# A change to a kernel

A Trainium2 kernel in raw Bass. Each change is traced through the code before it is run; then its result is given, and at the end why.

## The inputs

From the reference program:

~~~python
D_MODEL = 1024
BATCH = 1
SEQ = 2048
DEPTH = 1
CHUNK = 64
Q_BLOCK = 128
A_HEADS = 4
A_DH = D_MODEL // 16
B_HEADS = 8
B_DH = D_MODEL // 16
IDX_HEADS = 16
IDX_DH = 64
TOPK_MAX = 256
D_FF = 4 * D_MODEL
EPS = 1e-6
D_MIX = A_HEADS * 2 * A_DH + B_HEADS * B_DH
IN_SIZES = (A_HEADS * 2 * A_DH, A_HEADS * 2 * A_DH, A_HEADS * 2 * A_DH,
            B_HEADS * B_DH, B_DH, B_DH,
            IDX_HEADS * IDX_DH, IDX_DH, IDX_HEADS)
N_IN = sum(IN_SIZES)
kernel_name = "hybrid_diffattn_dsa_adaln_block"
_drawn_inputs = setup_inputs
def setup_inputs(seed: int = 0) -> dict:
    key = jax.random.key(seed)
    ks = jax.random.split(key, 16)
    nrm = jax.random.normal
    f32 = jnp.float32
    return {
        "x": nrm(ks[0], (BATCH, SEQ, D_MODEL), f32),
        "c": nrm(ks[1], (BATCH, D_MODEL), f32),
        "norm1_g": 1.0 + 0.02 * nrm(ks[2], (DEPTH, D_MODEL), f32),
        "norm2_g": 1.0 + 0.02 * nrm(ks[3], (DEPTH, D_MODEL), f32),
        "w_ada": nrm(ks[4], (DEPTH, D_MODEL, 6 * D_MODEL), f32) * D_MODEL ** -0.5,
        "b_ada": 0.02 * nrm(ks[5], (DEPTH, 6 * D_MODEL), f32),
        "w_in": nrm(ks[6], (DEPTH, D_MODEL, N_IN), f32) * D_MODEL ** -0.5,
        "lam_q1": 0.1 * nrm(ks[7], (DEPTH, A_DH), f32),
        "lam_k1": 0.1 * nrm(ks[8], (DEPTH, A_DH), f32),
        "lam_q2": 0.1 * nrm(ks[9], (DEPTH, A_DH), f32),
        "lam_k2": 0.1 * nrm(ks[10], (DEPTH, A_DH), f32),
        "subln_g": 1.0 + 0.02 * nrm(ks[11], (DEPTH, 2 * A_DH), f32),
        "w_out": nrm(ks[12], (DEPTH, D_MIX, D_MODEL), f32) * D_MIX ** -0.5,
        "w_ff1": nrm(ks[13], (DEPTH, D_MODEL, D_FF), f32) * D_MODEL ** -0.5,
        "w_ff2": nrm(ks[14], (DEPTH, D_FF, D_MODEL), f32) * D_FF ** -0.5,
        "final_g": 1.0 + 0.02 * nrm(ks[15], (D_MODEL,), f32),
    }
def setup_inputs(seed=0):
    import zlib
    import numpy as np
    out = dict(_drawn_inputs(seed))
    spreads = {}
    factors = {'norm2_g': 10.555,
     'lam_q1': 37.576,
     'lam_k1': 59.432,
     'lam_q2': 33.307,
     'lam_k2': 53.107,
     'subln_g': 7.725,
     'final_g': 7.947}
    for name, (base, spread) in spreads.items():
        noise = np.random.default_rng([zlib.crc32(name.encode()), seed]).standard_normal(out[name].shape)
        drawn = base * np.exp(spread * noise) if base else spread * noise
        out[name] = __import__('jax').numpy.asarray(drawn.astype(out[name].dtype))
    for name, factor in factors.items():
        out[name] = (out[name] * factor).astype(out[name].dtype)
    return out
~~~

## The kernel

This version passes the check below. Parts that the changes do not touch are left out, as marked.

~~~python
import math
from contextlib import ExitStack
import concourse.bass as bass
from concourse import mybir
F32 = mybir.dt.float32
F32R = mybir.dt.float32r
I32 = mybir.dt.int32
U8 = mybir.dt.uint8
I8 = mybir.dt.int8
ALU = mybir.AluOpType
ACT = mybir.ActivationFunctionType
AX = mybir.AxisListType
P = 128
SEQ = 2048
DM = 1024
KT = DM // P
FF = 4 * DM
NB = SEQ // P
GT = 512
NG = SEQ // GT
DH = 64
A_HEADS, B_HEADS, I_HEADS = 4, 8, 16
N_IN = 3280
CT = (N_IN + P - 1) // P
LAST_COLS = N_IN - (CT - 1) * P
R_AQ, R_AK, R_AV, R_BQ, R_BK, R_BV, R_IQ, R_IK, R_IW = 0, 512, 1024, 1536, 2048, 2112, 2176, 3200, 3264
TOPK = min(256, SEQ // 4)
EPS = 1e-6
LAM_INIT = 0.8 - 0.6 * math.exp(0.0)
BIG = 1e30
SLOPE_A = [2.0 ** (-8.0 * (h + 1) / A_HEADS) for h in range(A_HEADS)]
SLOPE_B = [2.0 ** (-8.0 * (h + 1) / B_HEADS) for h in range(B_HEADS)]
# ... lines 33 to 35 left out
SCH = 1024
QU = 3
TR = 3
PT = 3
LATENCY, SLACK = 0.1, 0.3
EARLY, LEAD = 0.3, -1.5
INDEX_TILES = list(range(R_IQ // P, CT))
SPLIT = 12
def bc(ap, n=P):
    return ap.partition_broadcast(n)
class Scratch:
    def __init__(self, nc):
# ... lines 48 to 51 left out
        self.gates = t("gates", [2, DM])
        self.mix = t("mix", [SEQ, DM])
        self.av = t("av", [A_HEADS * 2 * DH, SEQ])
        self.masks = nc.dram_tensor("dram_masks", [NB, P, SEQ], U8, kind="Internal").ap()
        self.ranks = t("ranks", [NB - SPLIT, P, SEQ])
        self.x1 = t("x1", [SEQ, DM])
        self.h2 = t("h2", [SEQ, DM])
        self.aop = t("aop", [7, FF // 2, SEQ // 2])
        self.w2_sums = t("w2_sums", [2, FF // 2, DM // 2])
class Keep:
    def __init__(self, nc, ctx):
        def sb(name, shape, dt=F32):
            return ctx.enter_context(nc.sbuf_tensor(name, shape, dt))
# ... lines 65 to 195 stand in the diff
    order += [(i, g) for i in range(EARLY, NI) for g in range(NG)]
    through = [1 + max(n for n, (i, _) in enumerate(order) if i == tile) for tile in range(NI)]
    with ExitStack() as ctx:
        def sb(name, shape, dt=F32):
# ... lines 200 to 206 stand in the diff
        u = sb("u", [P, 2, GT])
        w_raw = sb("w_raw", [P, KT, P])
        w_hi = sb("w_hi", [P, WS, KT, P], F32R)
        w_lo = sb("w_lo", [P, WS, KT, P], F32R)
        ev_hi = sb("ev_hi", [P, EV, GT], F32R)
# ... lines 212 to 218 stand in the diff
        s_std = sem("s_std")
        s_rstd = sem("s_rstd")
        s_xn = sem("s_x_normed")
        s_tp = sem("s_x_transposed")
# ... lines 223 to 225 left out
        s_w = sem("s_w_in")
        s_whi = sem("s_w_hi")
        s_wlo = sem("s_w_lo")
        s_mm = sem("s_products")
        s_ehi = sem("s_evac_hi")
# ... lines 231 to 259 stand in the diff
                    act.wait_ge(s_w, 16 * (i + 1))
                    if i >= WS:
                        act.wait_ge(s_mm, through[i - WS])
                    nc.scalar.activation(w_hi[:, i % WS], w_raw[:], ACT.Copy).then_inc(s_whi, 1)
                def evac(n):
                    act.wait_ge(s_mm, n + 1)
                    if n >= EV:
# ... lines 267 to 282 stand in the diff
                    nc.scalar.activation(rstd[:, cols], rstd[:, cols], ACT.Sqrt).then_inc(s_std, 1)
                def first_parts(g):
                    for k in range(KT):
                        if g and k == KT // 2:
# ... lines 287 to 292 stand in the diff
                first_parts(0)
                for g in range(1, NG):
                    norms(g)
                    evac(2 * g - 2)
                    first_parts(g)
                split_w(EARLY)
                for n in range(EARLY * NG - 2, len(order)):
                    evac(n)
                    i, g = order[n]
                    if i >= EARLY and g == 0 and i + 1 < NI:
                        split_w(i + 1)
            @block.vector
            def _(dve):
                def split_w(i):
                    dve.wait_ge(s_whi, i + 1)
                    nc.vector.tensor_tensor(w_lo[:, i % WS], w_raw[:], w_hi[:, i % WS].bitcast(F32),
                                            ALU.subtract).then_inc(s_wlo, 1)
# ... lines 310 to 320 stand in the diff
                    nc.vector.tensor_scalar(rstd[:, cols], ss[:, cols], 1.0 / DM, EPS, ALU.mult, ALU.add).then_inc(s_var, 1)
                    dve.wait_ge(s_std, g + 1)
# ... lines 323 to 329 stand in the diff
                        n = g * KT + k
                        if g and k == KT // 2:
                            evac(2 * g - 1)
                        if k < KT:
# ... lines 334 to 337 left out
                            nc.vector.tensor_scalar(u[:, k % 2, :], tps[:, k % 4, :], keep.cols[:, 0, k:k + 1],
                                                    keep.cols[:, 1, k:k + 1], ALU.mult, ALU.add).then_inc(s_u, 1)
                        if k:
# ... lines 341 to 349 stand in the diff
                    evac(2 * g - 2)
                    activations(g)
                split_w(EARLY)
                dve.wait_ge(s_sc, 2)
                for n in range(EARLY * NG - 2, len(order)):
                    evac(n)
# ... lines 356 to 370 stand in the diff
                def turn(g, part):
                    pe.wait_ge(s_xn, TG * (g + 1))
                    for k in range(part * KT // 2, (part + 1) * KT // 2):
                        n = g * KT + k
                        if n >= 4:
# ... lines 376 to 387 stand in the diff
                        if g + 1 < NG:
                            turn(g + 1, i)
                    else:
                        pe.wait_ge(s_wlo, i + 1)
                        unit(n, i, g)
REST_TILES = list(range(INDEX_TILES[0]))
FULL_TILES = range(R_AV // P, R_AV // P + 4)
IQU = 2
class Step:
    def __init__(self, kind, engine, cost, key, after=(), **fields):
        self.kind, self.engine, self.cost, self.key = kind, engine, cost, key
        self.after, self.end, self.of = list(after), None, None
        self.block, self.k, self.head, self.c = (fields.get(x) for x in ("block", "k", "head", "c"))
        self.width, self.unit, self.r, self.on_act = (fields.get(x) for x in ("width", "unit", "r", "on_act"))
        self.n, self.tile, self.g, self.part = (fields.get(x) for x in ("n", "tile", "g", "part"))
        self.chunks, self.last, self.marks, self.n_lo = fields.get("chunks"), fields.get("last"), None, None
def indexing_streams():
# ... lines 405 to 409 left out
    for k, b in enumerate(range(2, NB)):
# ... lines 411 to 429 left out
        last = put(chain, Step("start", "DVE", 2.2 + 1.1 * size, k + 1, [add], block=b, k=k, n=n))
        for r in range(TOPK_ROUNDS):
            on_act = r % 8 != 7
            where = k + 1 + 0.5 * r / TOPK_ROUNDS
            last = put(chain, Step("count", "ACT" if on_act else "DVE", (0.5 if on_act else 0.2) + (0.86 if on_act else 1.08) * size,
                                   where, [last], block=b, k=k, r=r, on_act=on_act))
            last = put(chain, Step("judge", "DVE", 0.4, where, [last], block=b, k=k, r=r, on_act=on_act,
                                   last=(r + 1) % 8 == 7))
# ... lines 438 to 440 left out
    for i, tile in enumerate(REST_TILES):
        before = [units[4 * (i - 1) - 1]] if i >= 2 else []
        split = put("split", Step("split", "ACT", 1.05, 100 + i - 1.5, before, tile=tile, n=i))
        lo = put("lo", Step("lo", "DVE", 1.25, 100 + i - 1.5, [split], tile=tile, n=i))
        for g in range(NG):
# ... lines 446 to 448 left out
            for k in range(KT):
                mm = put("mm", Step("mm", "PE", 0.68, where + k / 40, [lo] + ([units[m - 4].of] if m >= 4 else []),
# ... lines 451 to 460 left out
def indexing_plan():
    streams = indexing_streams()
    plan, at = [], {name: 0 for name in streams}
# ... lines 464 to 467 left out
        after = list(job.after)
# ... lines 469 to 494 left out
        _, name, job, begin = best
# ... lines 496 to 508 left out
def indexing(nc, keep, scr, w_in, ht_hi, ht_lo):
    w_view = w_in[0].rearrange("(k p) e -> p k e", p=P)
# ... lines 511 to 518 left out
    with ExitStack() as ctx:
        def sb(name, shape, dt=F32):
            return ctx.enter_context(nc.sbuf_tensor(name, shape, dt))
        def sem(name):
            return ctx.enter_context(nc.semaphore(name))
# ... lines 524 to 535 left out
        ev_hi = sb("r_ev_hi", [P, 2, GT], F32R)
        ev_lo = sb("r_ev_lo", [P, 2, GT], F32R)
        scale = sb("r_scale", [P, len(REST_TILES)])
        steps = sb("steps", [P, 2, TOPK_ROUNDS])
        tk = sb("tk", [P, 2, 8])
        sps = ctx.enter_context(nc.psum_tensor("isps", [P, 2, SCH], F32))
        ps = ctx.enter_context(nc.psum_tensor("r_ps", [P, 4, GT], F32))
        s_k = sem("s_ki_in")
        s_iwt = sem("s_iw_in")
        s_id = sem("s_ident_r")
# ... lines 546 to 550 left out
        s_acc = sem("s_index_summed")
# ... lines 552 to 556 left out
        s_v = sem("s_dve_chain2")
        s_w = sem("s_rest_w_in")
        s_whi = sem("s_rest_w_hi")
        s_wlo = sem("s_rest_w_lo")
        s_mm = sem("s_rest_products")
        s_ehi = sem("s_rest_evac_hi")
        s_elo = sem("s_rest_evac_lo")
        s_st = [sem(f"s_rest_stored{n}") for n in range(2)]
        s_sc = sem("s_rest_scales")
        TK_NT, TK_N, TK_G, TK_R, TK_LO, TK_HI, TK_NEED, TK_T = range(8)
        with nc.Block() as block:
            @block.sync
            def _(sp):
                def load_unit(n):
                    b, head, _ = units[n]
                    if n >= IQU:
                        sp.wait_ge(s_qk, units[n - IQU][2])
                    row = R_IQ + head * DH
                    for dst, src in ((q_hi, scr.proj_hi), (q_lo, scr.proj_lo)):
                        view = src[row:row + 2 * DH, b * P:(b + 1) * P].rearrange("(m p) q -> p m q", p=DH)
                        for r in range(2):
                            sp.dma_start(dst[r * DH:(r + 1) * DH, n % IQU].bitcast(F32), view).then_inc(s_q[n % IQU], 16)
                load_unit(0)
                for r, src in enumerate((scr.proj_hi, scr.proj_lo)):
                    sp.dma_start(ki[r * DH:(r + 1) * DH].bitcast(F32), src[R_IK:R_IK + DH, :]).then_inc(s_k, 16)
                for dst, src in ((w_hi, scr.proj_hi), (w_lo, scr.proj_lo)):
                    sp.dma_start(dst[0:I_HEADS].rearrange("h s k c -> h (s k c)").bitcast(F32),
                                 src[R_IW:R_IW + I_HEADS, :]).then_inc(s_iwt, 16)
                for n in range(1, len(units)):
                    load_unit(n)
            @block.gpsimd
            def _(pool):
                def load_w(i):
                    tile = REST_TILES[i]
                    if i:
                        pool.wait_ge(s_wlo, i)
                    pool.dma_start(w_raw[:], w_view[:, :, tile * P:(tile + 1) * P]).then_inc(s_w, 16)
# ... lines 594 to 713 left out
                def then(ins):
                    step[0] += 1
                    ins.then_inc(s_v, 1)
                    dve.wait_ge(s_v, step[0])
# ... lines 718 to 812 left out
    TG = GT // P
    with ExitStack() as ctx:
        def sb(name, shape, dt=F32):
            return ctx.enter_context(nc.sbuf_tensor(name, shape, dt))
        def sem(name):
            return ctx.enter_context(nc.semaphore(name))
# ... lines 819 to 821 left out
        ps = ctx.enter_context(nc.psum_tensor("v_psum", [P, 4, GT], F32))
        ps2 = ctx.enter_context(nc.psum_tensor("w_psum", [P, 4, GT], F32))
        s_in = [sem(f"s_v_in{n}") for n in range(2)]
        s_id = sem("s_ident_r")
        s_mm = sem("s_v_mm")
# ... lines 827 to 830 left out
            def _(sp):
                for g in range(NG):
                    if g >= 2:
                        sp.wait_ge(s_mm, (g - 1) * TG)
                    tok = slice(g * GT, (g + 1) * GT)
                    sp.dma_start(av[:, g % 2], scr.av[:, tok].rearrange("(c p) t -> p c t", p=P)).then_inc(s_in[g % 2], 16)
                    for part, src in enumerate((scr.proj_hi, scr.proj_lo)):
                        sp.dma_start(bv[:, g % 2, part].bitcast(F32), src[R_BV:R_BV + DH, tok]).then_inc(s_in[g % 2], 16)
            @block.scalar
            def _(act):
                nc.scalar.activation(ident_r[:], keep.ident[0:DH, 0:DH], ACT.Copy).then_inc(s_id, 1)
                for n in range(NB):
                    act.wait_ge(s_mm, n + 1)
                    nc.scalar.activation(va[:, n, :], ps[:, n % 4, :], ACT.Copy).then_inc(s_va, 1)
            @block.vector
            def _(dve):
                for n in range(NB):
                    dve.wait_ge(s_mm, n + 1)
                    nc.vector.tensor_copy(vb[:, n, :], ps2[:, n % 4, 0:DH]).then_inc(s_vb, 1)
            @block.tensor
            def _(pe):
                pe.wait_ge(s_id, 1)
                for n in range(NB):
                    g, t = n // TG, n % TG
                    if t == 0:
                        pe.wait_ge(s_in[g % 2], 48 * (g // 2 + 1))
                    if n >= 4:
                        pe.wait_ge(s_va, n - 3)
                        pe.wait_ge(s_vb, n - 3)
                    tok = slice(t * P, (t + 1) * P)
                    for c in range(4):
                        nc.tensor.transpose(ps[:, n % 4, c * P:(c + 1) * P], av[:, g % 2, c, tok], keep.ident[:])
                    for part in range(2):
                        mm = nc.tensor.matmul(ps2[:, n % 4, 0:DH], bv[:, g % 2, part, tok], ident_r[:],
                                              start=part == 0, stop=part == 1)
                    mm.then_inc(s_mm, 1)
# ... lines 867 to 870 left out
        def sb(name, shape, dt=F32):
            return ctx.enter_context(nc.sbuf_tensor(name, shape, dt))
        def sem(name):
            return ctx.enter_context(nc.semaphore(name))
        def there(tile, least=0):
            return not isinstance(tile, int) or least <= tile < NB
        def steps(eng, step, weights=None):
# ... lines 878 to 890 left out
        gcol = sb("gcol", [P, 2])
# ... lines 892 to 896 left out
        junk = sb("junk2", [P, DM])
# ... lines 898 to 904 left out
        s_c = sem("s_const_in")
        s_gc = sem("s_head_gains")
        s_g1 = sem("s_gate_in")
        s_w = [sem(f"s_wo_in{n}") for n in range(2)]
        s_wh = sem("s_wo_hi")
        s_wl = sem("s_wo_lo")
        s_in = [sem(f"s_mix_in{n}") for n in range(2)]
# ... lines 912 to 971 left out
            def _(act):
                def weights():
                    for k in range(KT):
                        act.wait_ge(s_w[k // 4], 64)
                        nc.scalar.activation(wo_hi[:, k, :], wo_raw[:, k, :], ACT.Copy).then_inc(s_wh, 1)
                act.wait_ge(s_gc, 1)
                def step(t, slot):
                    other = 1 - slot
                    if there(t + 1):
                        act.wait_ge(s_mt, t + 2)
                        if there(t - 1):
                            act.wait_ge(s_o, t)
                        nc.scalar.activation(mt_hi[:, other, 0:4], mps[:, 0:512].rearrange("p (k t) -> p k t", k=4),
                                             ACT.Copy, scale=gcol[:, 1:2])
                        nc.scalar.activation(mt_hi[:, other, 4:KT], mps[:, 512:DM].rearrange("p (k t) -> p k t", k=4),
                                             ACT.Copy).then_inc(s_mh, 1)
                    if there(t - 1):
                        act.wait_ge(s_x1, t)
                        nc.scalar.activation(junk[:], x1[:, other], ACT.Square, accum_out=ss[:, 0:1]).then_inc(s_ss, 1)
                        act.wait_ge(s_var, t)
                        nc.scalar.activation(ss[:, 2:3], ss[:, 1:2], ACT.Sqrt).then_inc(s_std, 1)
                    if there(t + 2):
                        act.wait_ge(s_hs, t + 3)
                        for h in range(4):
                            q = nc.scalar.activation(junk[:, h * P:(h + 1) * P], mix[:, slot, h * P:(h + 1) * P],
                                                     ACT.Square, scale=st[:, 1, h:h + 1], accum_out=st[:, 4, h:h + 1])
                        q.then_inc(s_sq, 1)
                        act.wait_ge(s_q, t + 3)
                        nc.scalar.activation(st[:, 6:8, :], st[:, 4:6, :], ACT.Sqrt).then_inc(s_r, 1)
                steps(act, step, weights)
# ... lines 1002 to 1015 left out
                    def then(ins):
                        n[0] += 1
                        ins.then_inc(s_vm, 1)
                        dve.wait_ge(s_vm, (t + 2) * HEAD_OPS + n[0])
# ... lines 1020 to 1123 left out
    KH = KT // 2
# ... lines 1125 to 1132 left out
        def sb(name, shape, dt=F32):
            return ctx.enter_context(nc.sbuf_tensor(name, shape, dt))
        def sem(name):
            return ctx.enter_context(nc.semaphore(name))
# ... lines 1137 to 1162 left out
        ps = ctx.enter_context(nc.psum_tensor("m_ps", [P, 8, GT], F32))
# ... lines 1164 to 1607 left out
                def then(ins):
                    step[0] += 1
                    ins.then_inc(c_ts, 1)
                    dve.wait_ge(c_ts, step[0])
# ... lines 1612 to 1784 left out
    def __init__(self, kind, engine, cost, key, group=None, after=(), score=None, **fields):
        self.kind, self.engine, self.cost, self.key, self.group = kind, engine, cost, key, group
        self.after, self.score, self.end = list(after), score, None
        self.n = self.relu = self.turn = self.read = self.marks = self.n_unit = None
        self.what, self.block, self.head = fields.get("what"), fields.get("block"), fields.get("head")
        self.m, self.c, self.chunks = fields.get("m"), fields.get("c"), fields.get("chunks")
        self.width, self.last, self.unit = fields.get("width"), fields.get("last"), fields.get("unit")
# ... lines 1792 to 1797 left out
        self.block, self.g, self.n, self.sparse, self.heads, self.tiles = block, g, n, g >= 2, [], block + 1
# ... lines 1799 to 1815 left out
    kept, last = {}, None
    for i in range(SPLIT, NB):
        length, size, where = P * (i + 1), P * (i + 1) / SCH, 6 * i - 18.0
        last = add("fetch", Job("fetch", "Q", 5.0, where, None, [last] if last else [], block=i, length=length))
        last = add("search", Job("start", "DVE", 2.2 + 1.1 * size, where, None, [last], block=i, length=length))
# ... lines 1821 to 1827 left out
        last = add("search", Job("mask", "DVE", 1.2 + 6.6 * size, where, None,
                                 [last] + ([kept[i - 1]] if i > SPLIT else []), block=i, length=length))
# ... lines 1830 to 1913 left out
    at = {name: 0 for name in streams}
# ... lines 1915 to 1919 left out
        after = list(job.after)
# ... lines 1921 to 1958 left out
        _, name, job, begin = best
# ... lines 1960 to 2006 left out
def attention(nc, keep, scr, va, vb, spent):
# ... lines 2008 to 2018 left out
    with ExitStack() as ctx:
        def sb(name, shape, dt=F32):
            return ctx.enter_context(nc.sbuf_tensor(name, shape, dt))
        def sem(name):
            return ctx.enter_context(nc.semaphore(name))
# ... lines 2024 to 2034 left out
        bias = sb("bias", [P, 2, SEQ])
# ... lines 2036 to 2052 left out
        s_exp = sem("s_exps")
# ... lines 2054 to 2063 left out
        s_v = sem("s_dve_chain2")
        s_io = sem("s_iota")
        s_id = sem("s_stacked")
# ... lines 2067 to 2071 left out
        TK_NT, TK_N, TK_G, TK_R, TK_LO, TK_HI, TK_NEED, TK_T = range(8)
        with nc.Block() as block:
# ... lines 2074 to 2272 left out
            def _(dve):
# ... lines 2274 to 2278 left out
                def then(ins):
                    dve.wait_ge(s_v, mark(ins))
# ... lines 2281 to 2288 left out
                for job in plan:
# ... lines 2290 to 2309 left out
                    elif job.kind == "count" and not job.on_act:
                        dve.wait_ge(s_thr, job.marks)
                        nc.vector.tensor_scalar(tie[:, 0:job.length], rank[:, 0:job.length], col(TK_T), None,
                                                ALU.is_ge, ALU.add, accum_out=col(TK_N)).then_inc(s_cnt, 1)
                    elif job.kind == "judge":
# ... lines 2315 to 2321 left out
                        if job.last:
                            then(ins)
                            ins = nc.vector.tensor_scalar(col(TK_T), col(TK_NT), -1.0, None, ALU.mult)
                        ins.then_inc(s_thr, 1)
                    elif job.kind == "mask":
# ... lines 2327 to 2336 left out
                        then(nc.vector.tensor_scalar(under, row, col(TK_HI), None, ALU.is_le, ALU.add,
                                                     accum_out=col(TK_N)))
# ... lines 2339 to 2345 left out
                        nc.vector.tensor_tensor(under, under, tied, ALU.subtract).then_inc(s_mask, 1)
# ... lines 2347 to 2355 left out
                    elif job.kind == "read":
# ... lines 2357 to 2372 left out
                        nc.vector.tensor_tensor_reduce(out=row[:, job.c * SCH:job.c * SCH + job.width],
                                                       in0=sps[:, job.score.n % 2, 0:job.width], in1=add, scale=1.0,
                                                       scalar=-3e38, op0=ALU.add, op1=ALU.max,
                                                       accum_out=st[:, job.c:job.c + 1]).then_inc(s_sf, 1)
# ... lines 2377 to 2383 left out
                    elif job.kind == "combine":
                        dve.wait_ge(s_exp, job.hm + 2)
                        a, b, r = job.hm % 8, (job.hm + 1) % 8, job.head % 8
                        then(nc.vector.reciprocal(fac[:, 0:1], stat[:, b, 3:4]))
                        then(nc.vector.tensor_scalar(fac[:, 1:2], stat[:, a, 3:4], fac[:, 0:1], keep.neg_lam[:],
                                                     ALU.mult, ALU.mult))
                        nc.vector.reciprocal(rinv[:, r:r + 1], stat[:, a, 3:4]).then_inc(s_rinv, 1)
# ... lines 2391 to 2395 left out
                    elif job.kind == "sums":
                        dve.wait_ge(s_exp, job.hm + 2)
                        a, r = job.hm % 8, job.head % 8
                        nc.vector.reciprocal(rinv[:, r:r + 2], stat[:, a:a + 2, 3]).then_inc(s_rinv, 1)
def hybrid_block(nc, x, c, norm1_g, norm2_g, w_ada, b_ada, w_in, lam_q1, lam_k1, lam_q2, lam_k2,
                 subln_g, w_out, w_ff1, w_ff2, final_g, out):
    scr = Scratch(nc)
# ... lines 2403 to 2413 stand in the diff
            va = inner.enter_context(nc.sbuf_tensor("va", [P, NB, 512], F32))
            vb = inner.enter_context(nc.sbuf_tensor("vb", [P, NB, DH], F32))
            values(nc, keep, scr, va, vb)
            attention(nc, keep, scr, va, vb, spent)
        output(nc, keep, scr, x, subln_g, w_out)
        mlp(nc, keep, scr, w_ff1, w_ff2, final_g, out)
_INS = ["x", "c", "norm1_g", "norm2_g", "w_ada", "b_ada", "w_in", "lam_q1", "lam_k1", "lam_q2", "lam_k2",
# ... lines 2421 to 2435 left out
~~~

## The check

Each version is built for the chip and then run in the instruction-level simulator with its race detector on. The run must end, and the outputs must be finite and agree with the reference within bounds. A version can fail by a data race, a semaphore race, a deadlock, NaN or inf, wrong values, a read of memory that it has not written, or a refusal by the build. The simulator fills memory that was never written with NaN and refuses most reads of bytes that still belong to an earlier tile.

## Change 1, to the kernel above

~~~diff
--- before.py
+++ after.py
@@ -65,131 +65,21 @@
         self.ident = sb("ident", [P, P])
         self.cols = sb("cols", [P, 4, KT])
         self.neg_lam = sb("neg_lam", [P, 1])
-def modulation(nc, keep, scr, c, norm1_g, norm2_g, w_ada, b_ada, lam_q1, lam_k1, lam_q2, lam_k2):
+def index_projection(nc, keep, scr, x, w_in, ht_hi, ht_lo, xt_first, c, norm1_g, norm2_g, w_ada, b_ada,
+                     lam_q1, lam_k1, lam_q2, lam_k2):
     EC = 6 * DM // GT
-    w_view = w_ada[0].rearrange("(p k) e -> p k e", k=KT)
-    with ExitStack() as ctx:
-        def sb(name, shape, dt=F32):
-            return ctx.enter_context(nc.sbuf_tensor(name, shape, dt))
-        def sem(name):
-            return ctx.enter_context(nc.semaphore(name))
-        WB = 3
-        w = sb("ada_w", [P, WB, KT, GT])
-        bias = sb("ada_bias", [P, 6 * DM])
-        mod = sb("ada_mod", [P, 6, DM])
-        gn = sb("ada_gn", [P, 2, DM])
-        rows = sb("ada_rows", [P, 2, DM])
-        ccol = sb("ccol", [P, KT])
-        ecol = sb("ecol", [P, KT])
-        cond = sb("cond", [P, KT])
-        ones = sb("ones", [P, P])
-        condb = sb("condb", [P, KT, P])
-        lamt = sb("lamt", [P, 4, DH])
-        lamj = sb("lamj", [P, DH])
-        lams = sb("lams", [P, 4])
-        acc = ctx.enter_context(nc.psum_tensor("ada_psum", [P, 4, GT], F32))
-        cps = ctx.enter_context(nc.psum_tensor("col_psum", [P, GT], F32))
-        s_in = sem("s_small_in")
-        s_gain = sem("s_bias_in")
-        s_w = [sem(f"s_ada_w{n}") for n in range(WB)]
-        s_exp = sem("s_c_exp")
-        s_cond = sem("s_cond")
-        s_mm = sem("s_ada_mm")
-        s_mod = sem("s_ada_mod")
-        s_rows = sem("s_ada_rows")
-        s_cps = sem("s_cols_mm")
-        s_lam = sem("s_lam")
-        s_v = sem("s_dve_step")
-        s_id = sem("s_ident")
-        s_gate = sem("s_gate_out")
-        s_keep = sem("s_keep")
-        with nc.Block() as block:
-            @block.sync
-            def _(sp):
-                sp.dma_start(ccol[:], c.rearrange("o (p k) -> p (o k)", k=KT)).then_inc(s_in, 16)
-                for n, x in enumerate((lam_q1, lam_k1, lam_q2, lam_k2)):
-                    sp.dma_start(lamt[:, n, :], bc(x[0])).then_inc(s_in, 16)
-                for e in range(EC):
-                    if e >= WB:
-                        sp.wait_ge(s_mm, e - WB + 1)
-                    sp.dma_start(w[:, e % WB], w_view[:, :, e * GT:(e + 1) * GT]).then_inc(s_w[e % WB], 16)
-                    if e == 1:
-                        sp.dma_start(bias[:], bc(b_ada[0])).then_inc(s_gain, 16)
-                        sp.dma_start(gn[:, 0, :], bc(norm1_g[0])).then_inc(s_gain, 16)
-                        sp.dma_start(gn[:, 1, :], bc(norm2_g[0])).then_inc(s_gain, 16)
-                sp.wait_ge(s_mod, EC)
-                sp.dma_start(scr.gates[0:1, :], mod[0:1, 2, :]).then_inc(s_gate, 16)
-                sp.dma_start(scr.gates[1:2, :], mod[0:1, 5, :]).then_inc(s_gate, 16)
-                sp.wait_ge(s_gate, 32)
-            @block.gpsimd
-            def _(pool):
-                nc.gpsimd.memset(keep.ident[:], 0.0).then_inc(s_id, 1)
-                pool.wait_ge(s_id, 1)
-                nc.gpsimd.affine_select(out=keep.ident[:], in_=keep.ident[:], compare_op=ALU.not_equal,
-                                        fill=1.0, base=0, pattern=[[-1, P]], channel_multiplier=1).then_inc(s_id, 1)
-            @block.scalar
-            def _(act):
-                act.wait_ge(s_in, 16 * 5)
-                nc.scalar.activation(ecol[:], ccol[:], ACT.Exp, scale=-1.0).then_inc(s_exp, 1)
-                act.wait_ge(s_lam, 2)
-                nc.scalar.activation(lams[:, 2:4], lams[:, 0:2], ACT.Exp).then_inc(s_exp, 1)
-            @block.vector
-            def _(dve):
-                step = [0]
-                def then(ins):
-                    step[0] += 1
-                    ins.then_inc(s_v, 1)
-                    dve.wait_ge(s_v, step[0])
-                nc.vector.memset(ones[:], 1.0)
-                dve.wait_ge(s_exp, 1)
-                then(nc.vector.tensor_scalar(ecol[:], ecol[:], 1.0, None, ALU.add))
-                then(nc.vector.reciprocal(ecol[:], ecol[:]))
-                then(nc.vector.tensor_tensor(cond[:], ccol[:], ecol[:], ALU.mult))
-                for k in range(KT):
-                    last = nc.vector.tensor_scalar(condb[:, k, :], ones[:], cond[:, k:k + 1], None, ALU.mult)
-                last.then_inc(s_cond, 1)
-                for n in range(2):
-                    nc.vector.tensor_tensor_reduce(out=lamj[:], in0=lamt[:, 2 * n, :], in1=lamt[:, 2 * n + 1, :],
-                                                   scale=1.0, scalar=0.0, op0=ALU.mult, op1=ALU.add,
-                                                   accum_out=lams[:, n:n + 1]).then_inc(s_lam, 1)
-                    dve.wait_ge(s_lam, n + 1)
-                dve.wait_ge(s_exp, 2)
-                nc.vector.scalar_tensor_tensor(out=keep.neg_lam[:], in0=lams[:, 3:4], scalar=-LAM_INIT,
-                                               in1=lams[:, 2:3], op0=ALU.add, op1=ALU.subtract).then_inc(s_keep, 1)
-                dve.wait_ge(s_gain, 16 * 3)
-                for e in range(EC):
-                    dve.wait_ge(s_mm, e + 1)
-                    nc.vector.tensor_tensor(mod[:, e // 2, (e % 2) * GT:(e % 2 + 1) * GT], acc[:, e % 4, :],
-                                            bias[:, e * GT:(e + 1) * GT], ALU.add).then_inc(s_mod, 1)
-                dve.wait_ge(s_mod, EC)
-                for n, m in enumerate((1, 4)):
-                    nc.vector.scalar_tensor_tensor(out=rows[:, n, :], in0=mod[:, m, :], scalar=1.0, in1=gn[:, n, :],
-                                                   op0=ALU.add, op1=ALU.mult).then_inc(s_rows, 1)
-                dve.wait_ge(s_cps, 1)
-                nc.vector.tensor_copy(keep.cols[:], cps[:, 0:4 * KT].rearrange("p (a k) -> p a k", a=4)).then_inc(s_keep, 1)
-            @block.tensor
-            def _(pe):
-                pe.wait_ge(s_cond, 1)
-                for e in range(EC):
-                    pe.wait_ge(s_w[e % WB], 16 * (e // WB + 1))
-                    if e >= 4:
-                        pe.wait_ge(s_mod, e - 3)
-                    for k in range(KT):
-                        mm = nc.tensor.matmul(acc[:, e % 4, :], condb[:, k, :], w[:, e % WB, k, :],
-                                              start=(k == 0), stop=(k == KT - 1))
-                    mm.then_inc(s_mm, 1)
-                pe.wait_ge(s_rows, 2)
-                for a, row in enumerate((rows[0:1, 0, :], mod[0:1, 0, :], rows[0:1, 1, :], mod[0:1, 3, :])):
-                    for k in range(KT):
-                        mm = nc.tensor.matmul(cps[:, a * KT + k:a * KT + k + 1], row[:, k * P:(k + 1) * P],
-                                              ones[0:1, 0:1], start=True, stop=True)
-                mm.then_inc(s_cps, 1)
-def index_projection(nc, keep, scr, x, w_in, ht_hi, ht_lo):
+    FIRST_CHUNKS = (2, 3, 0, 1)
+    CHUNKS = FIRST_CHUNKS + tuple(range(4, EC))
+    KH = KT // 2
+    B_SH1, B_SC1, B_G1, B_SH2, B_SC2, B_G2 = range(0, 6 * KT, KT)
+    VEC, TURNED = 64, 256
+    ada_view = w_ada[0].rearrange("(p k) e -> p k e", k=KT)
     w_view = w_in[0].rearrange("(k p) e -> p k e", p=P)
     x_view = x[0].rearrange("(g t p) d -> g p t d", p=P, t=GT // P)
     TG = GT // P
     EV = 2
-    WS = 3
+    WS = 2
+    PB = 3
     EARLY = 2
     NI = len(INDEX_TILES)
     order = [(i, g) for g in range(NG) for i in range(EARLY)]
@@ -200,7 +90,21 @@
             return ctx.enter_context(nc.sbuf_tensor(name, shape, dt))
         def sem(name):
             return ctx.enter_context(nc.semaphore(name))
-        xt = sb("xt", [P, 2, TG, DM])
+        xt_second = sb("xt", [P, TG, DM])
+        ada = sb("ada_w", [P, 2, KH, GT])
+        acc = sb("ada_sums", [P, 2, GT])
+        vec = sb("ada_vectors", [P, P])
+        vcol = sb("ada_vector_cols", [P, P])
+        mcol = sb("ada_cols", [P, KT])
+        gcol = sb("gate_cols", [P, P])
+        grow = sb("gate_rows", [2 * KT, P])
+        ccol = sb("ccol", [P, KT])
+        ecol = sb("ecol", [P, KT])
+        cond = sb("cond", [P, KT])
+        ones = sb("ones", [P, 2])
+        lamt = sb("lamt", [P, 4, DH])
+        lamj = sb("lamj", [P, DH])
+        lams = sb("lams", [P, 4])
         junk = sb("junk", [P, DM], mybir.dt.bfloat16)
         ss = sb("ss", [P, NB])
         rstd = sb("rstd", [P, NB])
@@ -212,7 +116,8 @@
         ev_lo = sb("ev_lo", [P, EV, GT], F32R)
         scale = sb("scale", [P, 1])
         tps = ctx.enter_context(nc.psum_tensor("tps", [P, 4, GT], F32))
-        ps = ctx.enter_context(nc.psum_tensor("ps", [P, 4, GT], F32))
+        ps = ctx.enter_context(nc.psum_tensor("ps", [P, PB, GT], F32))
+        cps = ctx.enter_context(nc.psum_tensor("col_psum", [P, GT], F32))
         s_x = [sem(f"s_x_in_{n}") for n in range(2)]
         s_ss = sem("s_sum_squares")
         s_var = sem("s_variance")
@@ -231,29 +136,93 @@
         s_elo = sem("s_evac_lo")
         s_st = [sem(f"s_stored{n}") for n in range(EV)]
         s_sc = sem("s_scales")
+        s_c = sem("s_c_in")
+        s_lin = sem("s_lam_in")
+        s_vec = sem("s_vectors_in")
+        s_exp = sem("s_c_exp")
+        s_lam = sem("s_lam")
+        s_id = sem("s_ident")
+        s_ones = sem("s_ones")
+        s_ada = [sem(f"s_ada_in{n}") for n in range(2)]
+        s_rest = [sem(f"s_ada_rest_in{n}") for n in range(2)]
+        s_acc = sem("s_ada_summed")
+        s_col = sem("s_ada_cols")
+        s_vt = sem("s_vectors_turned")
+        s_v = sem("s_dve_step")
+        s_cols = sem("s_norm1_cols")
+        s_gc = sem("s_gate_cols")
+        s_gt = sem("s_gates_turned")
+        s_gr = sem("s_gate_rows")
+        s_gate = sem("s_gate_out")
+        def xt(g):
+            return xt_second if g % 2 else xt_first
+        def ada_after(n):
+            i = (n - EARLY * NG) // 3
+            return len(FIRST_CHUNKS) + i if n >= EARLY * NG and (n - EARLY * NG) % 3 == 0 and i < EC - 4 else None
         with nc.Block() as block:
             @block.gpsimd
             def _(pool):
-                for i, tile in enumerate(INDEX_TILES):
+                def load_w(i):
+                    tile = INDEX_TILES[i]
                     cols = LAST_COLS if tile == CT - 1 else P
                     if i:
                         pool.wait_ge(s_wlo, i)
                     pool.dma_start(w_raw[:, :, 0:cols], w_view[:, :, tile * P:tile * P + cols]).then_inc(s_w, 16)
+                def load_ada(at):
+                    for h in range(2):
+                        pool.wait_ge(s_acc, KT * (at - 1) + KH * (h + 1))
+                        e = CHUNKS[at]
+                        pool.dma_start(ada[:, h], ada_view[:, h * KH:(h + 1) * KH, e * GT:(e + 1) * GT]).then_inc(s_rest[h], 16)
+                nc.gpsimd.memset(keep.ident[:], 0.0).then_inc(s_id, 1)
+                pool.wait_ge(s_id, 1)
+                nc.gpsimd.affine_select(out=keep.ident[:], in_=keep.ident[:], compare_op=ALU.not_equal,
+                                        fill=1.0, base=0, pattern=[[-1, P]], channel_multiplier=1).then_inc(s_id, 1)
+                pool.dma_start(vec[0:6 * KT, :], b_ada[0].rearrange("(a b) -> a b", b=P)).then_inc(s_vec, 16)
+                pool.dma_start(vec[6 * KT:7 * KT, :], norm1_g[0].rearrange("(a b) -> a b", b=P)).then_inc(s_vec, 16)
+                pool.dma_start(vec[7 * KT:8 * KT, :], norm2_g[0].rearrange("(a b) -> a b", b=P)).then_inc(s_vec, 16)
+                load_w(0)
+                for n, v in enumerate((lam_q1, lam_k1, lam_q2, lam_k2)):
+                    pool.dma_start(lamt[:, n, :], bc(v[0])).then_inc(s_lin, 16)
+                load_w(1)
+                load_w(2)
+                load_ada(4)
+                load_w(3)
+                load_w(4)
+                load_ada(5)
+                load_ada(6)
+                load_w(5)
+                load_ada(7)
+                load_w(6)
+                load_ada(8)
+                load_w(7)
+                load_ada(9)
+                load_ada(10)
+                load_w(8)
+                load_ada(11)
             @block.sync
             def _(sp):
-                for g in range(2):
-                    sp.dma_start(xt[:, g], x_view[g]).then_inc(s_x[g], 16)
+                sp.dma_start(ccol[:], c.rearrange("o (p k) -> p (o k)", k=KT)).then_inc(s_c, 16)
+                sp.dma_start(xt(0)[:], x_view[0]).then_inc(s_x[0], 16)
+                for at, e in enumerate(FIRST_CHUNKS):
+                    for h in range(2):
+                        if at:
+                            sp.wait_ge(s_acc, KT * (at - 1) + KH * (h + 1))
+                        sp.dma_start(ada[:, h], ada_view[:, h * KH:(h + 1) * KH, e * GT:(e + 1) * GT]).then_inc(s_ada[h], 16)
+                sp.dma_start(xt(1)[:], x_view[1]).then_inc(s_x[1], 16)
                 for n, (i, g) in enumerate(order):
                     if n % EARLY == 0 and n // EARLY + 2 < NG:
                         sp.wait_ge(s_tp, KT * (n // EARLY + 1))
-                        sp.dma_start(xt[:, n // EARLY % 2], x_view[n // EARLY + 2]).then_inc(s_x[n // EARLY % 2], 16)
+                        sp.dma_start(xt(n // EARLY)[:], x_view[n // EARLY + 2]).then_inc(s_x[n // EARLY % 2], 16)
                     sp.wait_ge(s_elo, n + 1)
                     row = INDEX_TILES[i] * P
                     for part, dst in ((ev_hi, scr.proj_hi), (ev_lo, scr.proj_lo)):
                         sp.dma_start(dst[row:row + P, g * GT:(g + 1) * GT],
                                      part[:, n % EV, :].bitcast(F32)).then_inc(s_st[n % EV], 16)
+                sp.wait_ge(s_gr, 1)
+                sp.dma_start(scr.gates.rearrange("n (k p) -> (n k) p", p=P), grow[:]).then_inc(s_gate, 16)
                 for slot in range(EV):
                     sp.wait_ge(s_st[slot], 32 * (len(order) // EV))
+                sp.wait_ge(s_gate, 16)
             @block.scalar
             def _(act):
                 def split_w(i):
@@ -267,16 +236,16 @@
                         act.wait_ge(s_st[n % EV], 32 * (n // EV))
                     if order[n][0] == NI - 1:
                         act.wait_ge(s_sc, 2)
-                        e = nc.scalar.activation(ev_hi[:, n % EV, :], ps[:, n % 4, :], ACT.Copy, scale=scale[:])
+                        e = nc.scalar.activation(ev_hi[:, n % EV, :], ps[:, n % PB, :], ACT.Copy, scale=scale[:])
                     else:
-                        e = nc.scalar.activation(ev_hi[:, n % EV, :], ps[:, n % 4, :], ACT.Copy)
+                        e = nc.scalar.activation(ev_hi[:, n % EV, :], ps[:, n % PB, :], ACT.Copy)
                     e.then_inc(s_ehi, 1)
                 def norms(g):
                     act.wait_ge(s_x[g % 2], 16 * (g // 2 + 1))
                     for t in range(TG):
                         if g or t:
                             act.wait_ge(s_ss, g * TG + t)
-                        nc.scalar.activation(junk[:], xt[:, g % 2, t, :], ACT.Square,
+                        nc.scalar.activation(junk[:], xt(g)[:, t, :], ACT.Square,
                                              accum_out=ss[:, g * TG + t:g * TG + t + 1]).then_inc(s_ss, 1)
                     act.wait_ge(s_var, g + 1)
                     cols = slice(g * TG, (g + 1) * TG)
@@ -287,6 +256,10 @@
                             evac(2 * g - 1)
                         act.wait_ge(s_u, g * KT + k + 1)
                         nc.scalar.activation(ht_hi[:, g, k, :], u[:, k % 2, :], ACT.Copy).then_inc(s_hh, 1)
+                act.wait_ge(s_c, 16)
+                nc.scalar.activation(ecol[:], ccol[:], ACT.Exp, scale=-1.0).then_inc(s_exp, 1)
+                act.wait_ge(s_lam, 2)
+                nc.scalar.activation(lams[:, 2:4], lams[:, 0:2], ACT.Exp).then_inc(s_exp, 1)
                 norms(0)
                 for i in range(EARLY):
                     split_w(i)
@@ -310,11 +283,57 @@
                 def evac(n):
                     dve.wait_ge(s_ehi, n + 1)
                     by = scale[:] if order[n][0] == NI - 1 else 1.0
-                    nc.vector.scalar_tensor_tensor(out=ev_lo[:, n % EV, :], in0=ps[:, n % 4, :], scalar=by,
+                    nc.vector.scalar_tensor_tensor(out=ev_lo[:, n % EV, :], in0=ps[:, n % PB, :], scalar=by,
                                                    in1=ev_hi[:, n % EV, :].bitcast(F32),
                                                    op0=ALU.mult, op1=ALU.subtract).then_inc(s_elo, 1)
+                    if ada_after(n) is not None:
+                        for h in range(2):
+                            ada_sums(ada_after(n), h)
+                step = [0]
+                def then(ins):
+                    step[0] += 1
+                    ins.then_inc(s_v, 1)
+                    dve.wait_ge(s_v, step[0])
+                def ada_sums(at, h):
+                    if at < 4:
+                        dve.wait_ge(s_ada[h], 16 * (at + 1))
+                    else:
+                        dve.wait_ge(s_rest[h], 16 * (at - 3))
+                    if h == 0 and at >= 2:
+                        dve.wait_ge(s_col, at - 1)
+                    for k in range(h * KH, (h + 1) * KH):
+                        if k == 0:
+                            ins = nc.vector.tensor_scalar(acc[:, at % 2, :], ada[:, h, k % KH, :], cond[:, k:k + 1], None,
+                                                          ALU.mult)
+                        else:
+                            dve.wait_ge(s_acc, KT * at + k)
+                            ins = nc.vector.scalar_tensor_tensor(out=acc[:, at % 2, :], in0=ada[:, h, k % KH, :],
+                                                                 scalar=cond[:, k:k + 1], in1=acc[:, at % 2, :],
+                                                                 op0=ALU.mult, op1=ALU.add)
+                        ins.then_inc(s_acc, 1)
+                def sums_of(block, dst):
+                    return nc.vector.tensor_tensor(dst, cps[:, block:block + KT], vcol[:, block:block + KT], ALU.add)
+                def norm_cols(n, scale_block, shift_block, done):
+                    dve.wait_ge(s_col, done)
+                    then(sums_of(scale_block, mcol[:]))
+                    nc.vector.scalar_tensor_tensor(out=keep.cols[:, 2 * n, :], in0=mcol[:], scalar=1.0,
+                                                   in1=vcol[:, (6 + n) * KT:(7 + n) * KT], op0=ALU.add, op1=ALU.mult)
+                    return sums_of(shift_block, keep.cols[:, 2 * n + 1, :])
+                nc.vector.memset(ones[:], 1.0).then_inc(s_ones, 1)
+                nc.vector.memset(vec[DH:P, :], 0.0).then_inc(s_ones, 1)
+                nc.vector.memset(gcol[:], 0.0).then_inc(s_ones, 1)
                 nc.vector.memset(scale[0:DH], 1.0).then_inc(s_sc, 1)
                 nc.vector.memset(scale[DH:P], IW_SCALE).then_inc(s_sc, 1)
+                dve.wait_ge(s_exp, 1)
+                then(nc.vector.tensor_scalar(ecol[:], ecol[:], 1.0, None, ALU.add))
+                then(nc.vector.reciprocal(ecol[:], ecol[:]))
+                then(nc.vector.tensor_tensor(cond[:], ccol[:], ecol[:], ALU.mult))
+                dve.wait_ge(s_lin, 64)
+                for n in range(2):
+                    nc.vector.tensor_tensor_reduce(out=lamj[:], in0=lamt[:, 2 * n, :], in1=lamt[:, 2 * n + 1, :],
+                                                   scale=1.0, scalar=0.0, op0=ALU.mult, op1=ALU.add,
+                                                   accum_out=lams[:, n:n + 1]).then_inc(s_lam, 1)
+                    dve.wait_ge(s_lam, n + 1)
                 def norms(g):
                     cols = slice(g * TG, (g + 1) * TG)
                     dve.wait_ge(s_ss, (g + 1) * TG)
@@ -323,7 +342,7 @@
                     nc.vector.reciprocal(rstd[:, cols], rstd[:, cols]).then_inc(s_rstd, 1)
                     dve.wait_ge(s_rstd, g + 1)
                     for t in range(TG):
-                        nc.vector.tensor_scalar(xt[:, g % 2, t, :], xt[:, g % 2, t, :],
+                        nc.vector.tensor_scalar(xt(g)[:, t, :], xt(g)[:, t, :],
                                                 rstd[:, g * TG + t:g * TG + t + 1], None, ALU.mult).then_inc(s_xn, 1)
                 def activations(g):
                     for k in range(KT + 1):
@@ -341,9 +360,22 @@
                             dve.wait_ge(s_hh, n)
                             nc.vector.tensor_tensor(ht_lo[:, g, k - 1, :], u[:, (k - 1) % 2, :],
                                                     ht_hi[:, g, k - 1, :].bitcast(F32), ALU.subtract).then_inc(s_hl, 1)
+                dve.wait_ge(s_vt, 1)
+                nc.vector.tensor_copy(vcol[:], cps[:, VEC:VEC + P])
+                for h in range(2):
+                    ada_sums(0, h)
+                dve.wait_ge(s_exp, 2)
+                nc.vector.scalar_tensor_tensor(out=keep.neg_lam[:], in0=lams[:, 3:4], scalar=-LAM_INIT,
+                                               in1=lams[:, 2:3], op0=ALU.add, op1=ALU.subtract)
+                ada_sums(1, 0)
                 norms(0)
+                ada_sums(1, 1)
                 for i in range(EARLY):
                     split_w(i)
+                for at in range(2, 4):
+                    for h in range(2):
+                        ada_sums(at, h)
+                then(norm_cols(0, B_SC1, B_SH1, 4))
                 activations(0)
                 for g in range(1, NG):
                     norms(g)
@@ -356,15 +388,21 @@
                     i, g = order[n]
                     if i >= EARLY and g == 0 and i + 1 < NI:
                         split_w(i + 1)
+                    if n == len(order) - 3:
+                        norm_cols(1, B_SC2, B_SH2, EC)
+                        sums_of(B_G1, gcol[:, 0:KT])
+                        sums_of(B_G2, gcol[:, KT:2 * KT]).then_inc(s_gc, 1)
+                        dve.wait_ge(s_gt, 1)
+                        nc.vector.tensor_copy(grow[:], cps[0:2 * KT, TURNED:TURNED + P]).then_inc(s_gr, 1)
             @block.tensor
             def _(pe):
                 def unit(n, i, g):
-                    if n >= 4:
-                        pe.wait_ge(s_elo, n - 3)
+                    if n >= PB:
+                        pe.wait_ge(s_elo, n - PB + 1)
                     m = 0
                     for k in range(KT):
                         for a, b in ((w_hi, ht_hi), (w_hi, ht_lo), (w_lo, ht_hi)):
-                            mm = nc.tensor.matmul(ps[:, n % 4, :], a[:, i % WS, k, :], b[:, g, k, :],
+                            mm = nc.tensor.matmul(ps[:, n % PB, :], a[:, i % WS, k, :], b[:, g, k, :],
                                                   start=(m == 0), stop=(m == 3 * KT - 1))
                             m += 1
                     mm.then_inc(s_mm, 1)
@@ -376,12 +414,32 @@
                             pe.wait_ge(s_u, n - 3)
                         for t in range(TG):
                             tr = nc.tensor.transpose(tps[:, k % 4, t * P:(t + 1) * P],
-                                                     xt[:, g % 2, t, k * P:(k + 1) * P], keep.ident[:])
+                                                     xt(g)[:, t, k * P:(k + 1) * P], keep.ident[:])
                         tr.then_inc(s_tp, 1)
+                def columns(at):
+                    pe.wait_ge(s_acc, KT * (at + 1))
+                    for j in range(GT // P):
+                        col = CHUNKS[at] * (GT // P) + j
+                        mm = nc.tensor.matmul(cps[:, col:col + 1], acc[:, at % 2, j * P:(j + 1) * P], ones[:, 0:1],
+                                              start=True, stop=True)
+                    mm.then_inc(s_col, 1)
+                pe.wait_ge(s_id, 2)
+                pe.wait_ge(s_vec, 48)
+                pe.wait_ge(s_ones, 3)
+                nc.tensor.matmul(cps[:, VEC:VEC + P], vec[:], keep.ident[:], start=True, stop=True).then_inc(s_vt, 1)
+                columns(0)
                 turn(0, 0)
+                for at in range(1, 4):
+                    columns(at)
                 turn(0, 1)
                 pe.wait_ge(s_wlo, EARLY)
                 for n, (i, g) in enumerate(order):
+                    if ada_after(n - 2) is not None:
+                        columns(ada_after(n - 2))
+                    if n == len(order) - 1:
+                        pe.wait_ge(s_gc, 1)
+                        nc.tensor.matmul(cps[:, TURNED:TURNED + P], gcol[:], keep.ident[:], start=True,
+                                         stop=True).then_inc(s_gt, 1)
                     if i < EARLY:
                         pe.wait_ge(s_hl, KT * (g + 1))
                         unit(n, i, g)
@@ -2403,11 +2461,14 @@
     with ExitStack() as ctx:
         keep = Keep(nc, ctx)
         first = nc.free_semaphores[0]
-        modulation(nc, keep, scr, c, norm1_g, norm2_g, w_ada, b_ada, lam_q1, lam_k1, lam_q2, lam_k2)
+        with ExitStack() as over:
+            over.enter_context(nc.sbuf_tensor("before_last_group", [P, (NG - 1) * KT, GT], F32))
+            xt_first = over.enter_context(nc.sbuf_tensor("xt_first", [P, GT // P, DM], F32))
         with ExitStack() as inner:
             ht_hi = inner.enter_context(nc.sbuf_tensor("ht_hi", [P, NG, KT, GT], F32R))
             ht_lo = inner.enter_context(nc.sbuf_tensor("ht_lo", [P, NG, KT, GT], F32R))
-            index_projection(nc, keep, scr, x, w_in, ht_hi, ht_lo)
+            index_projection(nc, keep, scr, x, w_in, ht_hi, ht_lo, xt_first, c, norm1_g, norm2_g, w_ada, b_ada,
+                             lam_q1, lam_k1, lam_q2, lam_k2)
             indexing(nc, keep, scr, w_in, ht_hi, ht_lo)
         spent = range(first, nc.free_semaphores[0])
         with ExitStack() as inner:
~~~

### Trace

1. Hunks in order.
- `modulation` is removed and folded into `index_projection`; `WS` 3→2, `PB = 3`, `CHUNKS = (2,3,0,1,4..11)`, `VEC, TURNED = 64, 256`.
- SBUF: `xt` becomes `xt_second` plus `xt_first`; new `ada`, `acc`, `vec`, `vcol`, `mcol`, `gcol`, `grow` and the small tensors.
- PSUM: `ps` has 3 banks, `cps` 1, `tps` 4.
- New semaphores `s_c` … `s_gate`; helpers `xt`, `ada_after`.
- Pool: ident, `vec` and `lamt` loads, `load_w`, `load_ada`. SP: `ccol`, first four `ada` chunks, gate store.
- ACT: `n % PB`, two `Exp`.
- DVE: `ada_sums`, `sums_of`, `norm_cols`, memsets, `vcol` copy, `neg_lam`, gate columns.
- PE: `n % PB`, `columns`, matmuls with `vec` and `gcol`.
- Top level: `xt_first` is allocated, freed, then passed on.

2. Counts. `CT = 26`, `INDEX_TILES = 17..25`, `NI = 9`, `len(order) = 8 + 28 = 36`. `ada_after` is set at n = 8, 11, …, 29 and gives at = 4..11. `load_w(0..8)` covers all nine tiles. PSUM takes 4 + 3 + 1 = 8 banks, exactly the number per partition.

3. `xt_first` aliasing. `before_last_group` is 24 × 512 × 4 = 49152 bytes and `xt_first` 16384, so with allocation in order it lies on `ht_hi[:, 3]`. Is it still read when ACT writes `ht_hi[:, 3]`? The last read is `turn(2, ·)`. ACT's write waits `s_u ≥ 25`, after the DVE read of `tps` for group 3, whose transposes follow `turn(2)` on PE. The `s_tp` wait in `activations` lies in left-out lines 334 to 337. The later readers use the name `ht_hi`, written by ACT first. The Trainium skill does not say how a freed tensor is treated; no finding rests on it.

4. `ada` reload. SP at = 1, h = 0 waits `s_acc ≥ 4`, the four readers of half 0 at chunk 0; h = 1 waits 8. Pool at = 4 waits 28 and 32; at = 11 waits 84 and 88. Each equals the end of the previous chunk's half. DVE waits `s_ada[h] ≥ 16(at+1)` or `s_rest[h] ≥ 16(at−3)`, one DMA in flight per semaphore.

5. `acc` slots. At at = 2, h = 0 DVE waits `s_col ≥ 1`, so `columns(0)` has read slot 0. The chain waits `s_acc ≥ 8·at + k` before each add. `columns(at)` waits `8(at+1)`. Both directions are closed by those lines.

6. Progress with `WS = 2`. ACT `split_w(2)` waits `s_mm ≥ through[0] = 7`. PE unit 6 needs `s_hl ≥ 32` and `s_elo ≥ 4`, then `turn` is finished; ACT has issued `first_parts(3)` and `evac(4)`, `evac(5)` before. Pool: `load_w(4)` waits `s_wlo ≥ 4` (DVE at n = 8, after `ada_sums(4)`, loaded earlier). `load_ada(6)` needs `ada_sums(5)` at n = 11, before `load_w(5)` is needed at n = 16. `columns(4)` runs at PE n = 10 and needs only DVE `evac(8)`. At the start, PE `turn(0, 0)` waits `s_xn`, produced by DVE `norms(0)` before `ada_sums(2)` needs anything beyond `s_col ≥ 1`. At the end, DVE n = 33 waits `s_col ≥ 12` (PE n = 31), then `s_gt`; PE unit 34 needs `s_elo ≥ 32`, already given, and then the `gcol` matmul runs. No cycle appears.

7. `ps` with three banks. Unit 3 waits `s_elo ≥ 1`, unit 35 waits 33; each is the last reader of bank `n % 3`, and DVE's read follows ACT's through `s_ehi`. Ordered.

8. `vec`. DMAs fill rows 0..63, `memset(vec[DH:P])` rows 64..127; PE waits `s_vec ≥ 48`, `s_ones ≥ 3`. The product is `vec.T`, so `vcol[:, 0:48]` is the bias in columns and 48..63 the gains. Chunk e writes `cps` columns 4e..4e+3, matching blocks of 8. The indices agree with the removed code.

9. The `cps` bank at the start. PE issues the `vec` matmul (`then_inc(s_vt, 1)`), then `columns(0)`, which waits `s_acc ≥ 8` and writes `cps[:, 8:12]`. DVE waits `s_vt ≥ 1` and issues `nc.vector.tensor_copy(vcol[:], cps[:, VEC:VEC + P])` with no increment of its own. Does anything put the end of that read before PE's writes into the same bank? Only the increments of the later `ada_sums(0, ·)` instructions on DVE. The columns are disjoint, but the Trainium skill (PSUM — Partial Sum Buffer) states that two engines collide per bank and quadrant whatever the address. Eight instructions on a FIFO queue lie between; the order rests on a later instruction's completion covering an earlier read. This one is left as a weaker doubt.

10. `vcol` read after write on DVE. The copy carries no increment. First reader: `sums_of(scale_block, mcol[:])` in `norm_cols(0, …)`, after many `s_acc` waits on later DVE instructions. The Trainium skill (VectorE: DVE Perf Modes) says a same-engine read after write needs a semaphore or an intervening op; intervening ops with waits exist here. The same holds for `keep.cols[:, 0]`, written without increment, followed by `then(...)` on the next instruction.

11. `mcol` at the end. `norm_cols(1, …)` writes `mcol` after the much earlier read in `norm_cols(0, …)`; `then` orders the write before its reader. Its returned instruction, writing `keep.cols[:, 3]`, has no increment, and is read only in later blocks.

12. `cps` during `norm_cols(0, B_SC1, B_SH1, 4)`. DVE waits `s_col ≥ 4` and reads columns 0..15. PE's next write, `columns(4)` at n = 10, waits `s_acc ≥ 40`, given by DVE instructions issued after `then(norm_cols(...))` waited on the last read. Fully ordered by semaphores.

13. `gcol` and the final matmul. The memset of `gcol` increments `s_ones`; DVE never waits on it, but PE waits 3 before `s_vt`, and DVE waits `s_vt`, so the later writes are ordered. `sums_of(B_G1, gcol[:, 0:KT])` has no increment; the next instruction, `sums_of(B_G2, …)`, increments `s_gc`, and PE reads both. The removed code used this pattern (`condb`, only `last.then_inc(s_cond, 1)`), and the Trainium skill (PSUM — Partial Sum Buffer) states the VectorE queue is strict FIFO with engine-attached updates firing at completion. On that basis the last increment covers the earlier instruction, which also answers step 9: `s_acc ≥ 8` follows the copy. `grow` is copied after `s_gt`, stored after `s_gr`; rows 0..15 match `(n k) p`.

14. `keep.ident` for `turn`: `pe.wait_ge(s_id, 2)` precedes it. `s_exp`: DVE waits 1, then 2, after two increments from ACT; the second needs `s_lam ≥ 2`, produced after the first wait. `cond` is written under `then`. `s_w` waits are one load at a time through `s_wlo`.

15. Values. The ada sum moves to fp32 DVE accumulation over k and a partition sum by matmul with `ones`; each matmul has `start=True, stop=True`, which clears bits only, so earlier columns survive. The last tile's `w_raw` columns past `LAST_COLS` hold tile 24's data, written memory.

16. Weighing. No deadlock, unwritten read or index error follows from the printed lines. SBUF drops 24 KiB (`xt` half, one `WS` slot pair) and gains about 22.5 KiB. The riskiest new accesses are the `vcol` copy against `columns(0)`, closed by `pe.wait_ge(s_acc, KT * (at + 1))`, and the `xt_first` overlay, ordered through `s_u`. A pass is expected, with a data race as the remaining risk.

Verdict before the run: it passes the check (chance of passing: 62 in 100).

### Result

The version passed the check. It also gave the right result on a Trainium2 chip.

## Why change 1 passed

A near version failed with a data race:

~~~text
PsumBankConflict: PSUM bank conflict (core 0): PE WRITE(col_psum) and the earlier DVE READ(col_psum) both use PSUM bank 7, partitions 0-31, and nothing orders them: the earlier instruction is DVE instruction #22 and engine PE is only synchronized with DVE instructions through #20.
Prior Instruction I-536 : DVE TensorCopy wait:S[s_vectors_turned]>=1 out=[dt.float32@ada_vector_cols_set:[[128, 128], [1, 128]]] in=[dt.float32@col_psum_set+64:[[512, 128], [1, 128]]] 
[cut]
~~~

From that version to this one:

~~~diff
--- before.py
+++ after.py
@@ -145,4 +145,5 @@
         s_ones = sem("s_ones")
         s_ada = [sem(f"s_ada_in{n}") for n in range(2)]
+        s_rest = [sem(f"s_ada_rest_in{n}") for n in range(2)]
         s_acc = sem("s_ada_summed")
         s_col = sem("s_ada_cols")
@@ -172,5 +173,5 @@
                         pool.wait_ge(s_acc, KT * (at - 1) + KH * (h + 1))
                         e = CHUNKS[at]
-                        pool.dma_start(ada[:, h], ada_view[:, h * KH:(h + 1) * KH, e * GT:(e + 1) * GT]).then_inc(s_ada[h], 16)
+                        pool.dma_start(ada[:, h], ada_view[:, h * KH:(h + 1) * KH, e * GT:(e + 1) * GT]).then_inc(s_rest[h], 16)
                 nc.gpsimd.memset(keep.ident[:], 0.0).then_inc(s_id, 1)
                 pool.wait_ge(s_id, 1)
@@ -295,5 +296,8 @@
                     dve.wait_ge(s_v, step[0])
                 def ada_sums(at, h):
-                    dve.wait_ge(s_ada[h], 16 * (at + 1))
+                    if at < 4:
+                        dve.wait_ge(s_ada[h], 16 * (at + 1))
+                    else:
+                        dve.wait_ge(s_rest[h], 16 * (at - 3))
                     if h == 0 and at >= 2:
                         dve.wait_ge(s_col, at - 1)
@@ -357,4 +361,6 @@
                             nc.vector.tensor_tensor(ht_lo[:, g, k - 1, :], u[:, (k - 1) % 2, :],
                                                     ht_hi[:, g, k - 1, :].bitcast(F32), ALU.subtract).then_inc(s_hl, 1)
+                dve.wait_ge(s_vt, 1)
+                nc.vector.tensor_copy(vcol[:], cps[:, VEC:VEC + P])
                 for h in range(2):
                     ada_sums(0, h)
@@ -362,6 +368,4 @@
                 nc.vector.scalar_tensor_tensor(out=keep.neg_lam[:], in0=lams[:, 3:4], scalar=-LAM_INIT,
                                                in1=lams[:, 2:3], op0=ALU.add, op1=ALU.subtract)
-                dve.wait_ge(s_vt, 1)
-                nc.vector.tensor_copy(vcol[:], cps[:, VEC:VEC + P])
                 ada_sums(1, 0)
                 norms(0)
~~~

The tightest place is the `col_psum` bank, where DVE reads `cps[:, VEC:VEC + P]` (columns 64 to 191) while PE writes single columns in `columns(at)`. The Trainium skill (PSUM — Partial Sum Buffer) states that two engines on one bank and quadrant collide even at different addresses, so disjoint columns protect nothing.

Here `nc.vector.tensor_copy(vcol[:], cps[:, VEC:VEC + P])` stands before `ada_sums(0, h)`. `columns(0)` opens with `pe.wait_ge(s_acc, KT * (at + 1))`, which is 8, and all eight increments come from DVE instructions issued after the copy. The message shows the checker's rule: PE is synchronized with DVE through an instruction number, so a wait on a later DVE compute instruction covers the earlier read.

In the near version the copy stood after `ada_sums(0, h)` and the `neg_lam` instruction. The message gives PE as synchronized "through #20" and the copy, I-536, as #22: the last add of chunk 0, then `neg_lam`, then the copy. The printed part does not name the PE write; it is a matmul of `columns(0)`, writing columns 8 to 11, since #20 is what `s_acc` ≥ 8 gives and `columns(1)` waits `s_acc` ≥ 16, which follows the copy. The `s_rest` lines of the diff do not touch `col_psum`. No chip run of the near version is shown; by the same page, two such accesses that overlap in time raise `PSUM_COLLISION`.

The trace in hindsight. Steps 9 and 13 decided it: the copy precedes the increments behind `s_acc` ≥ 8. The near version's message confirms that rule and settles step 9's doubt.

Step 6's "then `turn` is finished" holds in the sense that no turn remains at unit 6: `turn(g + 1, i)` is skipped for g = 3, so the last turn, `turn(3, 1)`, follows unit 5. Step 16's "gains about 22.5 KiB" recounts to about 23.4 KiB: `ada` 16, `acc` 4, four 512-byte tensors 2, small tensors about 1.4. The 24 KiB drop is counted apart and holds.

Step 3 rested on left-out lines and a guessed allocation order; the pass settles the overlay.

To carry over. When a change packs several PE results into one PSUM bank, check each DVE read of that bank that carries no increment: the next PE write into the same bank and quadrant must be ordered after that read, for example by a wait on an increment from that read or from a DVE compute instruction issued after it, even where the columns differ.
